# A change to a kernel

A Trainium2 kernel in Tile for eight cores. Each change is traced through the code before it is run; then its result is given, and at the end why.

## The inputs

From the reference program:

~~~python
D_MODEL = 2048
BATCH = 1
SEQ = 512
DEPTH = 1
CHUNK = 64
PLE_DIM = 256
DN_HEADS = 16
DN_HEAD_DIM = 128
DN_WIDTH = DN_HEADS * DN_HEAD_DIM
SHORT_CONV = 4
CONV_CH = D_MODEL
CONV_KERNEL = 31
N_BRANCHES = 2
EPS = 1e-6
IN_SIZES = (3 * DN_WIDTH,
            DN_WIDTH,
            DN_HEADS,
            DN_HEADS,
            2 * CONV_CH,
            CONV_CH,
            N_BRANCHES * D_MODEL)
IN_COLS = sum(IN_SIZES)
kernel_name = "hybrid_gdn_conformer_streaming_block"
_drawn_inputs = setup_float32
def setup_float32(seed: int = 0) -> dict:
    key = jax.random.key(0)
    ks = jax.random.split(key, 24)
    f32 = jnp.float32
    nrm = lambda k, shape, s: jax.random.normal(k, shape, f32) * s
    gain = lambda k, shape: 1.0 + 0.05 * jax.random.normal(k, shape, f32)
    dt = jnp.exp(jax.random.uniform(ks[7], (DEPTH, DN_HEADS), f32, np.log(1e-3), np.log(1e-1)))
    return {
        "x": nrm(ks[0], (BATCH, SEQ, D_MODEL), 1.0),
        "p": nrm(ks[1], (DEPTH, BATCH, SEQ, PLE_DIM), 1.0),
        "g_pre": gain(ks[2], (DEPTH, D_MODEL)),
        "w_in": nrm(ks[3], (DEPTH, D_MODEL, IN_COLS), D_MODEL ** -0.5),
        "b_gate": nrm(ks[4], (DEPTH, N_BRANCHES * D_MODEL), 0.02),
        "w_conv_qkv": nrm(ks[5], (DEPTH, SHORT_CONV, 3 * DN_WIDTH), SHORT_CONV ** -0.5),
        "a_log": jnp.log(jax.random.uniform(ks[6], (DEPTH, DN_HEADS), f32, 1.0, 16.0)),
        "dt_bias": dt + jnp.log(-jnp.expm1(-dt)),
        "g_dn_out": gain(ks[8], (DEPTH, DN_HEAD_DIM)),
        "w_dw": nrm(ks[9], (DEPTH, CONV_KERNEL, CONV_CH), CONV_KERNEL ** -0.5),
        "b_dw": nrm(ks[10], (DEPTH, CONV_CH), 0.02),
        "ln_g": gain(ks[11], (DEPTH, CONV_CH)),
        "ln_b": nrm(ks[12], (DEPTH, CONV_CH), 0.02),
        "w_br_a": nrm(ks[13], (DEPTH, DN_WIDTH, D_MODEL), DN_WIDTH ** -0.5),
        "w_br_b": nrm(ks[14], (DEPTH, CONV_CH, D_MODEL), CONV_CH ** -0.5),
        "w_out": nrm(ks[15], (DEPTH, D_MODEL, D_MODEL), D_MODEL ** -0.5),
        "g_post": gain(ks[16], (DEPTH, D_MODEL)),
        "w_ple_gate": nrm(ks[17], (DEPTH, D_MODEL, D_MODEL), D_MODEL ** -0.5),
        "w_ple_proj": nrm(ks[18], (DEPTH, PLE_DIM, D_MODEL), PLE_DIM ** -0.5),
        "g_ple": gain(ks[19], (DEPTH, D_MODEL)),
    }
def setup_float32(seed=0):
    import zlib
    import numpy as np
    out = dict(_drawn_inputs(seed))
    spreads = {}
    factors = {'b_gate': 8.0, 'b_dw': 4.292, 'ln_g': 3.024, 'ln_b': 8.0}
    for name, (base, spread) in spreads.items():
        noise = np.random.default_rng([zlib.crc32(name.encode()), seed]).standard_normal(out[name].shape)
        drawn = base * np.exp(spread * noise) if base else spread * noise
        out[name] = __import__('jax').numpy.asarray(drawn.astype(out[name].dtype))
    for name, factor in factors.items():
        out[name] = (out[name] * factor).astype(out[name].dtype)
    return out
def setup_inputs():
    return {k: jnp.asarray(v).astype(jnp.bfloat16) for k, v in setup_float32(0).items()}
~~~

## The kernel

This version passes the check below. Parts that the changes do not touch are left out, as marked.

~~~python
import numpy as np
import ml_dtypes
from concourse import mybir, bass
import concourse.tile as tile
from concourse.libnrt import PhysicalAddress, get_dma_mask_from_physical, logical_to_physical_core_id
BF = mybir.dt.bfloat16
F32 = mybir.dt.float32
I32 = mybir.dt.int32
ACTF = mybir.ActivationFunctionType
ALU = mybir.AluOpType
G8 = [list(range(8))]
D = 2048
S = 512
KT = 16
EPS = 1e-6
ALL = ("core_a", "core_b", "hbm")
SEG = dict(q=0, k=2048, v=4096, za=6144, b=8192, a=8208, g1=8224, g2=10272, zb=12320, ga=14368, gb=16416)
def input_shard_spec():
    return {
        "a_log": (None, ALL),
        "dt_bias": (None, ALL),
        "w_dw": (None, None, ALL),
# ... lines 23 to 33 left out
def _consts():
    i = np.arange(128)
    eye = np.eye(128)
    U = (i[:, None] <= i[None, :]).astype(np.float64)
    Mneg = np.where(i[None, :] < i[:, None], -30000.0, 0.0)
    cols = [eye, U, Mneg]
    for l in range(7):
        B = 1 << l
# ... lines 42 to 53 left out
def kernel(tc, ins, outs):
    nc = tc.nc
    out = outs[0]
    V, A, PE, PL, SP = nc.vector, nc.scalar, nc.tensor, nc.gpsimd, nc.sync
    ctab = nc.inline_tensor(_consts(), name="ctab")
    NCON = 128 * 3 + 64 * 8
    from contextlib import ExitStack
    es = ExitStack()
    with es:
        P = es.enter_context(tc.sbuf_pool(name="main", bufs=1))
        WP = es.enter_context(tc.sbuf_pool(name="wp", bufs=6))
        dl_cm = tc.sbuf_pool(name="dl", bufs=1)
        DL = dl_cm.__enter__()
        TP = es.enter_context(tc.sbuf_pool(name="tmp", bufs=2, side="right"))
        early_cm = tc.sbuf_pool(name="early", bufs=1, side="right")
        E = early_cm.__enter__()
        PA = es.enter_context(tc.psum_pool(name="pacc", bufs=2))
        PD = es.enter_context(tc.psum_pool(name="pd", bufs=6))
        def acc(name="acc"):
            return PA.tile([128, 512], F32, name=name, tag="acc")
        def pd(shape, dt=F32, name="pd"):
            return PD.tile(shape, dt, name=name, tag="pd")
        pid = nc.sync.partition_id()
        w_in = ins["w_in"]
        vr16 = P.tile([16, 128], BF, name="vr16")
        vr = P.tile([64, 256], BF, name="vr")
        V.memset(vr[:], 0.0)
        con = P.tile([128, NCON], BF, name="con")
        al = P.tile([128, 2], BF, name="al")
        dtb = P.tile([128, 2], BF, name="dtb")
        gple = P.tile([128, 256], BF, name="gple")
        gpo = P.tile([128, 256], BF, name="gpo")
        wab = P.tile([128, KT, 4], BF, name="wab")
        xt = [E.tile([128, D], BF, name=f"x{c}", tag=f"x{c}") for c in range(4)]
        def loadx(c):
            SP.dma_start(out=xt[c][:], in_=ins["x"][0, c * 128:(c + 1) * 128, :])
        def loadw(name):
            t = WP.tile([128, KT, 256], BF, name=f"w_{name}", tag="w")
            SP.dma_start(out=t[:], in_=w_in[0, :, bass.ds(pid * 256 + SEG[name], 256)].rearrange("(k p) c -> p k c", p=128))
            return t
# ... lines 94 to 99 left out
        W = {}
        W["g2"] = WP.tile([128, KT, 256], BF, name="w_g2", tag="w")
# ... lines 102 to 122 left out
        I_ = con[:, 0:128]
        U_ = con[:, 128:256]
        MN = con[:, 256:384]
        mneg = [con[:, 384 + 64 * l:384 + 64 * (l + 1)] for l in range(7)]
        mU0 = con[:, 384 + 448:384 + 512]
        st_own = P.tile([128, 8], F32, name="st_own")
        ub_own = [P.tile([128, 2, 256], BF, name=f"ubo{z}") for z in range(2)]
        oa_own = [P.tile([128, 2, 128], BF, name=f"oao{c}") for c in range(4)]
        mx_own = [P.tile([128, 2, 128], BF, name=f"mxo{c}") for c in range(4)]
        x1_own = [P.tile([128, 2, 128], BF, name=f"x1n{c}") for c in range(4)]
        s2_own = [P.tile([128, 1], F32, name=f"s2o{c}") for c in range(4)]
        s3_own = [P.tile([128, 2 if c == 3 else 1], F32, name=f"s3o{c}") for c in range(4)]
        fo_own = [P.tile([128, 256], BF, name=f"foo{c}") for c in range(4)]
        cc = {}
        def open_cc(tiles):
            cm = tc.collective(replica_groups=G8, shared_outs=[t[:] for t in tiles], sems=len(tiles))
            x = cm.__enter__()
            cc["cm"], cc["x"] = cm, x
            cc["sem"] = {id(t): x.sems[n] for n, t in enumerate(tiles)}
        def close_cc():
            cc["cm"].__exit__(None, None, None)
        def gather(dst, src):
            d, s = dst[:], src[:]
            if len(s.shape) == 3:
                d = d.rearrange("p r a b -> p r (a b)")
                s = s.rearrange("p a b -> p (a b)")
            ccx, sem = cc["x"], cc["sem"][id(dst)]
            d2 = d
            if len(d.shape) == 2:
                d2 = d.rearrange("p (r f) -> p r f", r=8)
            inc = ccx.remote_dma_broadcast_einops(d2, s, remote_sem=sem, repeat="R p f -> S p R f")
            ccx.wait_inc(sem, inc, acquire=[dst[:]])
        ones = P.tile([128, 1], BF, name="ones")
        V.memset(ones[:], 1.0)
        A.preload_act_table_set("natural_log_exp_and_others")
        gv = P.tile([128, 16], F32, name="gv")
        cv = P.tile([128, 2, 64], F32, name="cv")
        wz = E.tile([128, 512], BF, name="wz")
        V.memset(wz[:], 0.0)
        pw = acc("warm")
        def warm(n):
            for _ in range(n):
                w_ = PE.matmul(pw[:], lhsT=wz[:, 0:128], rhs=wz[:], start=True, stop=True)
            return w_
        warm(8)
        ssx = P.tile([128, 4, 2], F32, name="ssx")
        rx = P.tile([128, 4], F32, name="rx")
        hT = P.tile([128, KT, S], BF, name="hT")
        epsc = P.tile([128, 1], F32, name="epsc")
        V.memset(epsc[:], EPS)
        depsc = P.tile([128, 1], F32, name="depsc")
        V.memset(depsc[:], D * EPS)
        def after(i, j):
            tc.add_manual_dep(i.ins, j.ins.name, mybir.DependencyInfo(mybir.DependencyClass.NoSync, mybir.DependencyReason.DATA), reason="engine order")
# ... lines 177 to 179 left out
        def xstat(c):
            junk = E.tile([128, D], BF, name="junk", tag="junk", bufs=1)
            junv = E.tile([128, D], BF, name="junv", tag="junv", bufs=1)
            HX = (1088, 1280, 1024, 1216)[c]
# ... lines 184 to 186 left out
            lnv = TP.tile([128, 1], F32, name="lnv")
            ln_ = A.activation(out=lnv[:], in_=ssx[:, c, 0:1], func=ACTF.Ln, scale=1.0 / D, bias=ssx[:, c, 1:2])
            ex_ = A.activation(out=rx[:, c:c + 1], in_=lnv[:], func=ACTF.Exp, scale=-0.5)
            dg = TP.tile([128, 128], BF, name="dg")
# ... lines 191 to 209 left out
        def ghalf(nm, hf, z):
            if z == 0:
                psg2[nm, hf] = acc() if nm == "g2" else pd([128, 512])
            zs_ = slice(z * 256, z * 256 + 256)
            for kt in range(KT):
                so["pe"].append(PE.matmul(psg2[nm, hf][:, zs_], lhsT=W[nm][:, kt, hf * 128:(hf + 1) * 128], rhs=hT[:, kt, zs_], start=(kt == 0), stop=(kt == KT - 1)))
        def gchunk(hf, c, k0, k1):
            if ("g2", hf) not in psg2:
                psg2["g2", hf] = acc()
            for kt in range(k0, k1):
                so["pe"].append(PE.matmul(psg2["g2", hf][:, c * 128:c * 128 + 128], lhsT=W["g2"][:, kt, hf * 128:(hf + 1) * 128], rhs=hT[:, kt, c * 128:c * 128 + 128], start=(kt == 0), stop=(kt == KT - 1)))
# ... lines 221 to 245 left out
        NSO = len(so["pe"])
# ... lines 247 to 260 left out
        def gth(hf):
            th = E.tile([128, S], BF, name=f"th{hf}")
            th_ = A.activation(out=th[:], in_=psg2["g2", hf][:], func=ACTF.Tanh, scale=0.5)
            after(th_, ld0)
            ths.append(th)
            return th_
# ... lines 267 to 271 left out
        hbg = P.tile([128, 2, 2], F32, name="hbg")
        V.tensor_scalar(out=hbg[:], in0=cv[:, :, 12:14], scalar1=0.5, scalar2=None, op0=ALU.mult)
        hdw = P.tile([128, 2, 32], F32, name="hdw")
# ... lines 275 to 284 left out
        def proj(w, hf, halves=False):
            ps = acc()
            for z in ((0, 256), (256, 512)) if halves else ((0, 512),):
                mml.clear()
                for kt in range(KT):
                    mml.append(PE.matmul(ps[:, z[0]:z[1]], lhsT=w[:, kt, hf * 128:(hf + 1) * 128], rhs=hT[:, kt, z[0]:z[1]], start=(kt == 0), stop=(kt == KT - 1)))
            return ps
        KC = 31
        upad = DL.tile([128, 2, S + 32], BF, name="upad")
        PL.memset(upad[:, :, 0:32], 0.0)
        uc = DL.tile([128, 2, S], F32, name="uc")
        ucb = DL.tile([128, 2, S], BF, name="ucb")
        def glu(hf):
            ps1 = psg2["g1", 0] if hf == 0 else proj(W["g1"], hf)
            return V.scalar_tensor_tensor(out=upad[:, hf, 32:], in0=ths[hf][:], scalar=1.0, in1=ps1[:], op0=ALU.add, op1=ALU.mult)
# ... lines 300 to 304 left out
        ab = P.tile([128, 4, 4], F32, name="ab")
        V.tensor_copy(out=ab[:], in_=psab[:])
        alf = P.tile([128, 2], F32, name="alf")
        after(A.activation(out=alf[:], in_=al[:], func=ACTF.Exp), ld)
        dtf = P.tile([128, 2], F32, name="dtf")
        after(V.tensor_copy(out=dtf[:], in_=dtb[:]), ht_i)
        beta = P.tile([128, 8], F32, name="beta")
        gb_ = P.tile([128, 8], BF, name="gb_")
        eb = P.tile([128, 8], F32, name="eb")
        ya_ = P.tile([128, 8], F32, name="ya_")
# ... lines 315 to 319 left out
        na = P.tile([128, 8], F32, name="na")
        V.scalar_tensor_tensor(out=na[:], in0=ya_[:], scalar=-1.0, in1=ya_[:], op0=ALU.mult, op1=ALU.min)
        sp = P.tile([128, 8], F32, name="sp")
        after(A.activation(out=sp[:], in_=na[:], func=ACTF.Exp), ld)
# ... lines 324 to 333 left out
        gc = P.tile([128, 16], F32, name="gc")
        V.tensor_copy(out=gc[:], in_=psg[:])
        ngc = P.tile([128, 8], F32, name="ngc")
        V.tensor_scalar(out=ngc[:], in0=gc[:, 0:8], scalar1=-1.0, scalar2=None, op0=ALU.mult)
        glm = P.tile([128, 8], F32, name="glm")
        V.tensor_tensor(out=glm[:], in0=gc[:, 8:16], in1=gc[:, 0:8], op=ALU.subtract)
        eg = P.tile([128, 8], F32, name="eg")
        after(A.activation(out=eg[:], in_=gc[:, 0:8], func=ACTF.Exp), ld)
        egl = P.tile([128, 8], F32, name="egl")
        after(A.activation(out=egl[:], in_=gc[:, 8:16], func=ACTF.Exp), ld)
        eke = P.tile([128, 8], F32, name="eke")
        after(A.activation(out=eke[:], in_=glm[:], func=ACTF.Exp), ld)
        DT = DL.tile([128, 8, 128], BF, name="DT")
        Eg = DL.tile([128, 2, S], BF, name="Eg")
        last_exp = None
        for h in range(2):
# ... lines 350 to 354 left out
            dm = E.tile([128, 4, 128], F32, name="dm", tag="dm", bufs=1)
# ... lines 356 to 363 left out
        def rsqrt(out_, x, n, tag, E_=None):
            rq.clear()
            e = E_ or V
            y = TP.tile([128, n], F32, name="rs_y", tag=f"rsy{tag}")
            t = TP.tile([128, n], F32, name="rs_t", tag=f"rst{tag}")
# ... lines 369 to 384 left out
        ssn = P.tile([128, 16], F32, name="ssn")
        rk = P.tile([128, 8], F32, name="rk")
        bs = P.tile([128, 8], F32, name="bs")
        epq = P.tile([128, 4, 2], F32, name="epq")
# ... lines 389 to 391 left out
        for h in range(2):
            X = DL.tile([128, 4, 128], BF, name=f"X{h}")
            Y = DL.tile([128, 4, 128], BF, name=f"Y{h}")
# ... lines 395 to 399 left out
        def half(t, l, which):
            B = 1 << l
            return t[:].rearrange("p m (n two b) -> p two (m n) b", two=2, b=B)[:, which]
        def halfm(t, m, l, which):
            B = 1 << l
            return t[:, m, :].rearrange("p (n two b) -> p two n b", two=2, b=B)[:, which]
        def pview(ps, l):
            B = 1 << l
            return ps[:].rearrange("p m (n b) -> p (m n) b", b=B)
        zms = []
        def level0(h):
            N, X, Y = Ns[h], Xs[h], Ys[h]
# ... lines 412 to 414 left out
            z0 = DL.tile([128, 4, 64], BF, name="z0", tag="z0", bufs=2)
# ... lines 416 to 418 left out
            x0 = DL.tile([128, 4, 64], BF, name="x0t", tag="z0", bufs=2)
# ... lines 420 to 422 left out
        def level(l, hs):
            B = 1 << l
            nb = 64 // B
            Zl, pz = [], []
            for h in hs:
                Z = DL.tile([128, 4, 128], BF, name="Z", tag="Z", bufs=4)
# ... lines 429 to 441 left out
            for h in hs:
                X, Y, Z = Xs[h], Ys[h], Zl[hs.index(h)]
# ... lines 444 to 453 left out
        def tok(h):
# ... lines 455 to 463 left out
            vk = DL.tile([128, 4, 256], BF, name=f"vk{h}")
            Ke = DL.tile([128, 4, 128], BF, name=f"Ke{h}")
# ... lines 466 to 472 left out
        pads = [E.tile([128, S + 4], BF, name=f"pad{n}") for n in range(3)]
# ... lines 474 to 478 left out
        def qkvproj(s, nm, hf):
# ... lines 480 to 483 left out
            pc = E.tile([128, S], F32, name="pre", tag="pre", bufs=1)
# ... lines 485 to 487 left out
            t = DL.tile([128, S], BF, name=f"{nm}T{hf}", tag=f"r{nm}{hf}")
# ... lines 489 to 492 left out
        def sumsq(nm, h):
            ps = pd([128, 4])
            sq = DL.tile([128, S], BF, name="sq", tag="sq", bufs=2)
            A.activation(out=sq[:], in_=qkvT[nm, h][:], func=ACTF.Square)
            for c in range(4):
                PE.matmul(ps[:, c:c + 1], lhsT=sq[:, c * 128:(c + 1) * 128], rhs=ones[:], start=True, stop=True)
            return ps
        def frontq(h):
            V.tensor_scalar(out=epq[:, :, h], in0=sumsq("q", h)[:], scalar1=128.0 * EPS, scalar2=128.0 * EPS * EPS, op0=ALU.mult, op1=ALU.add)
        def front(h):
# ... lines 503 to 515 left out
            N = DL.tile([128, 4, 128], BF, name=f"N{h}")
# ... lines 517 to 519 left out
        def qkmat(h):
            kn, qn = qkvT["k", h], qkvT["q", h]
            psQ = pd([128, 4, 128])
            for c in range(4):
                cs = slice(c * 128, (c + 1) * 128)
                PE.matmul(psQ[:, c, :], lhsT=kn[:, cs], rhs=qn[:, cs], start=True, stop=True)
            QK = DL.tile([128, 4, 128], BF, name=f"QK{h}")
            V.tensor_tensor(out=QK[:], in0=DT[:, 4 * h:4 * h + 4, :], in1=psQ[:], op=ALU.mult)
            qd = DL.tile([128, S], BF, name=f"qd{h}")
            V.tensor_tensor(out=qd[:], in0=qn[:], in1=Eg[:, h, :], op=ALU.mult)
            hd[h]["qd"] = qd
            QKs.append(QK)
# ... lines 532 to 538 left out
        qkvproj(0, "q", 1)
        after(silus[2], padcp[3])
        frontq(0)
        level(2, [0, 1])
        qkvproj(2, "v", 0)
        qkmat(0)
        frontq(1)
        level(3, [0, 1])
        qkvproj(2, "v", 1)
        early_cm.__exit__(None, None, None)
        g1_cm = tc.sbuf_pool(name="g1", bufs=1, side="right", reuse_waits="tile")
        GP = g1_cm.__enter__()
        st_all = GP.tile([128, 8, 8], F32, name="st_all")
        ub_all = [GP.tile([128, 8, 2, 256], BF, name=f"uba{z}") for z in range(2)]
        oa_all = [GP.tile([128, 8, 2, 128], BF, name=f"oaa{c}") for c in range(4)]
        open_cc([st_all] + ub_all + oa_all)
        wpp = P.tile([128, 2, 256], BF, name="wpp")
        SP.dma_start(out=wpp[:], in_=ins["w_ple_proj"][0].rearrange("(k p) c -> p k c", p=128))
        pT_in = DL.tile([128, 4, 256], BF, name="pin")
        SP.dma_start(out=pT_in[:], in_=ins["p"][0, 0].rearrange("(c p) f -> p c f", p=128))
        xown = P.tile([128, 4, 256], BF, name="xown")
        SP.dma_start(out=xown[:], in_=ins["x"][0, :, bass.ds(pid * 256, 256)].rearrange("(c p) f -> p c f", p=128))
        W["zb"] = loadw("zb")
        W["za"] = loadw("za")
        W["ga"] = loadw("ga")
        W["gb"] = loadw("gb")
        def loadw2(name):
            t = WP.tile([128, KT, 256], BF, name=f"w_{name}", tag="w")
            SP.dma_start(out=t[:], in_=ins[name][0].rearrange("(k p) c -> p k c", p=128))
            return t
        wbra = loadw2("w_br_a")
        wbrb = loadw2("w_br_b")
        wout = loadw2("w_out")
        wpg = loadw2("w_ple_gate")
        pTT = DL.tile([128, 2, S], BF, name="pTT")
        for k in range(2):
            ps = pd([128, 4, 128], BF)
            for c in range(4):
                PE.transpose(ps[:, c, :], pT_in[:, c, k * 128:(k + 1) * 128], I_)
            A.activation(out=pTT[:, k, :], in_=ps[:].rearrange("p c t -> p (c t)"), func=ACTF.Copy)
        eh = P.tile([128, 4, 256], BF, name="eh")
        for g in range(2):
            ps = pd([128, 2, 256])
            for m in range(2):
                c = 2 * g + m
                for k in range(2):
                    PE.matmul(ps[:, m, :], lhsT=pTT[:, k, c * 128:(c + 1) * 128], rhs=wpp[:, k, :], start=(k == 0), stop=(k == 1))
            A.activation(out=eh[:, 2 * g:2 * g + 2, :], in_=ps[:], func=ACTF.Copy)
        qkmat(1)
        level(4, [0, 1])
        tok(0)
        level(5, [0, 1])
        tok(1)
        level(6, [0, 1])
        zbs = []
        for hf in range(2):
            ps = proj(W["zb"], hf)
            zb = DL.tile([128, S], BF, name=f"zb{hf}")
            after(A.activation(out=zb[:], in_=ps[:], func=ACTF.Silu), silus[2])
            zbs.append(zb)
        zs = []
        for h in range(2):
            ps = proj(W["za"], h)
            zt = P.tile([128, S], BF, name=f"zs{h}")
            A.activation(out=zt[:], in_=ps[:], func=ACTF.Silu)
            zs.append(zt)
        for h in range(2):
            X, vk = Xs[h], hd[h]["vk"]
            WU = DL.tile([128, 4, 256], BF, name=f"WU{h}")
            for g in range(2):
                ps = pd([128, 2, 256])
                for m in range(2):
                    PE.matmul(ps[:, m, :], lhsT=X[:, 2 * g + m, :], rhs=vk[:, 2 * g + m, :], start=True, stop=True)
                for m in range(2):
                    c = 2 * g + m
                    if g == 0:
                        A.activation(out=WU[:, c, :], in_=ps[:, m, :], func=ACTF.Copy, scale=bs[:, 4 * h + c:4 * h + c + 1])
                    else:
                        V.tensor_scalar(out=WU[:, c, :], in0=ps[:, m, :], scalar1=bs[:, 4 * h + c:4 * h + c + 1], scalar2=None, op0=ALU.mult)
            hd[h]["WU"] = WU
        Ss = [[None] * 4 for _ in range(2)]
        for h in range(2):
            WU, Ke, QK, qd = hd[h]["WU"], hd[h]["Ke"], QKs[h], hd[h]["qd"]
            psq = pd([128, 3, 128])
            for c in range(3):
                PE.matmul(psq[:, c, :], lhsT=Ke[:, c, :], rhs=WU[:, c, 128:256], start=True, stop=True)
            Qs = DL.tile([128, 3, 128], BF, name=f"Qs{h}")
            qs_i = A.activation(out=Qs[:], in_=psq[:], func=ACTF.Copy)
            psp = pd([128, 2, 128])
            for c in (1, 2):
                PE.matmul(psp[:, c - 1, :], lhsT=WU[:, c, 0:128], rhs=Ke[:, c, :], start=True, stop=True)
            PT = DL.tile([128, 2, 128], BF, name=f"PT{h}")
            for c in (1, 2):
                V.scalar_tensor_tensor(out=PT[:, c - 1, :], in0=I_, scalar=egl[:, 4 * h + c:4 * h + c + 1], in1=psp[:, c - 1, :], op0=ALU.mult, op1=ALU.subtract)
            psr = pd([128, 3, 128])
            for c in (1, 2, 3):
                PE.matmul(psr[:, c - 1, :], lhsT=WU[:, c, 0:128], rhs=QK[:, c, :], start=True, stop=True)
            RT = DL.tile([128, 3, 128], BF, name=f"RT{h}")
            V.tensor_tensor(out=RT[:], in0=qd[:, 128:512].rearrange("p (c t) -> p c t", c=3), in1=psr[:], op=ALU.subtract)
            Ss[h][1] = Qs[:, 0, :]
            hd[h]["RT"], hd[h]["PT"], hd[h]["Qs"] = RT, PT, Qs
        for c in (1, 2):
            for h in range(2):
                PT, Qs = hd[h]["PT"], hd[h]["Qs"]
                pS = pd([128, 128])
                PE.matmul(pS[:], lhsT=PT[:, c - 1, :], rhs=Ss[h][c], start=True, stop=True)
                sn = DL.tile([128, 128], BF, name=f"S{h}_{c}")
                sn_i = V.tensor_tensor(out=sn[:], in0=Qs[:, c, :], in1=pS[:], op=ALU.add)
                Ss[h][c + 1] = sn[:]
        pss = pd([128, 8])
        t1s, psos, t1q, oaq = [], [], [], []
        for c in range(4):
            cs = slice(c * 128, (c + 1) * 128)
            pso = pd([128, 2, 128])
            for h in range(2):
                WU, QK = hd[h]["WU"], QKs[h]
                PE.matmul(pso[:, h, :], lhsT=WU[:, c, 128:256], rhs=QK[:, c, :], start=True, stop=(c == 0))
                if c > 0:
                    PE.matmul(pso[:, h, :], lhsT=Ss[h][c], rhs=hd[h]["RT"][:, c - 1, :], start=False, stop=True)
            sqo = DL.tile([128, 2, 128], BF, name="sqo", tag="sqo", bufs=2)
            A.activation(out=sqo[:], in_=pso[:], func=ACTF.Square)
            for h in range(2):
                PE.matmul(pss[:, 2 * c + h:2 * c + h + 1], lhsT=sqo[:, h, :], rhs=ones[:], start=True, stop=True)
            psos.append(pso)
        ms = TP.tile([128, 8], F32, name="ms", tag="ms")
        V.scalar_tensor_tensor(out=ms[:], in0=pss[:], scalar=1.0 / 128, in1=epq[:].rearrange("p c h -> p (c h)"), op0=ALU.mult, op1=ALU.add)
        rob = TP.tile([128, 8], BF, name="rob", tag="rob")
        rsqrt(rob[:], ms[:], 8, "o")
        osd = list(rq)
        convs = []
        NP = 10
        for tp in range(NP):
            pr = DL.tile([128, S], F32, name="prl", tag="prl", bufs=6)
            src = upad[:, 1, 2 + tp:2 + tp + S]
            if tp == 0:
                A.activation(out=uc[:, 1, :], in_=src, func=ACTF.Identity, scale=hdw[:, 1, 0:1], bias=hdw[:, 1, 31:32])
            else:
                pr_i = A.activation(out=pr[:], in_=src, func=ACTF.Copy, scale=hdw[:, 1, tp:tp + 1])
                if tp >= 6:
                    after(pr_i, silus[0])
                PL.tensor_tensor(out=uc[:, 1, :], in0=uc[:, 1, :], in1=pr[:], op=ALU.add)
        marks = [silus[1]] * 4 + [silus[2]] * 4 + [silus[3]] * 4 + [silus[4]] * 2 + [silus[5]] * 2 + [kes[0]] * 2 + [kes[1]] * 3
        NQ = NP + len(marks)
        uc2 = DL.tile([128, S], F32, name="uc2")
        for tp, mark in zip(range(NP, NQ), marks):
            src = upad[:, 1, 2 + tp:2 + tp + S]
            pr = uc2 if tp == NP else DL.tile([128, S], F32, name="prl", tag="prl", bufs=6)
            after(A.activation(out=pr[:], in_=src, func=ACTF.Copy, scale=hdw[:, 1, tp:tp + 1]), mark)
            if tp > NP:
                PL.tensor_tensor(out=uc2[:], in0=uc2[:], in1=pr[:], op=ALU.add)
        for hf in range(2):
            if hf == 0:
                convs.append(V.tensor_scalar(out=uc[:, hf, :], in0=upad[:, hf, 2:2 + S], scalar1=hdw[:, hf, 0:1], scalar2=hdw[:, hf, 31:32], op0=ALU.mult, op1=ALU.add))
            for tp in range(1 if hf == 0 else NQ, KC):
                dst = ucb if tp == KC - 1 else uc
                convs.append(V.scalar_tensor_tensor(out=dst[:, hf, :], in0=upad[:, hf, 2 + tp:2 + tp + S], scalar=hdw[:, hf, tp:tp + 1], in1=uc[:, hf, :], op0=ALU.mult, op1=ALU.add))
        after(V.tensor_tensor(out=ucb[:, 1, :], in0=uc[:, 1, :], in1=uc2[:], op=ALU.add), sn_i)
        pst = pd([128, 8])
        squ = DL.tile([128, 2, S], BF, name="squ")
        for hf in range(2):
            squ_i = A.activation(out=squ[:, hf, :], in_=ucb[:, hf, :], func=ACTF.Square)
        for j, src in ((0, ucb), (1, squ)):
            for c in range(4):
                for hf in range(2):
                    pst_i = PE.matmul(pst[:, j * 4 + c:j * 4 + c + 1], lhsT=src[:, hf, c * 128:(c + 1) * 128], rhs=ones[:], start=(hf == 0), stop=(hf == 1))
        V.tensor_copy(out=st_own[:], in_=pst[:])
        gather(st_all, st_own)
        stt = P.tile([128, 8], F32, name="stt")
        lnq = []
        lnq.append(V.tensor_reduce(out=stt[:], in_=st_all[:].rearrange("p r s -> p s r"), axis=mybir.AxisListType.X, op=ALU.add))
        var = P.tile([128, 4], F32, name="var")
        lnq.append(V.scalar_tensor_tensor(out=var[:], in0=stt[:, 0:4], scalar=-1.0 / D, in1=stt[:, 0:4], op0=ALU.mult, op1=ALU.mult))
        lnq.append(V.tensor_tensor(out=var[:], in0=stt[:, 4:8], in1=var[:], op=ALU.add))
        lnq.append(V.scalar_tensor_tensor(out=var[:], in0=var[:], scalar=0.0, in1=depsc[:].to_broadcast([128, 4]), op0=ALU.max, op1=ALU.add))
        lny = P.tile([128, 4], F32, name="lny")
        rsqrt(lny[:], var[:], 4, "ln")
        lnq += rq
        lnr = P.tile([128, 8], F32, name="lnr")
        lnq.append(V.tensor_scalar(out=lnr[:, 0:4], in0=lny[:], scalar1=float(D) ** 0.5, scalar2=None, op0=ALU.mult))
        lnq.append(V.scalar_tensor_tensor(out=lnr[:, 4:8], in0=stt[:, 0:4], scalar=-(float(D) ** -0.5), in1=lny[:], op0=ALU.mult, op1=ALU.mult))
        lnh = P.tile([128, 2, 8], BF, name="lnh")
        lnq.append(V.tensor_copy(out=lnh[:, 0, :], in_=lnr[:]))
        ln_i = V.tensor_tensor(out=lnh[:, 1, :], in0=lnr[:], in1=lnh[:, 0, :], op=ALU.subtract)
        lnq.append(ln_i)
        for c in range(4):
            cs = slice(c * 128, (c + 1) * 128)
            t1 = DL.tile([128, 2, 128], BF, name=f"t1_{c}")
            for h in range(2):
                t1q.append(V.scalar_tensor_tensor(out=t1[:, h, :], in0=psos[c][:, h, :], scalar=cv[:, 0, 17:18], in1=zs[h][:, cs], op0=ALU.mult, op1=ALU.mult))
            t1s.append(t1)
        for c in range(4):
            psb = pd([128, 2, 128])
            for h in range(2):
                ob_i = PE.matmul(psb[:, h, :], lhsT=rob[:, 2 * c + h:2 * c + h + 1].to_broadcast([128, 128]), rhs=I_, start=True, stop=True)
                if c == 0 and h == 0:
                    ob_0 = ob_i
            oa_i = V.tensor_tensor(out=oa_own[c][:], in0=t1s[c][:], in1=psb[:], op=ALU.mult)
            oaq.append(oa_i)
            gather(oa_all[c], oa_own[c])
        L = lnq
        dq = osd + t1q[0:2] + [convs[-1]] + oaq[0:1] + t1q[2:4] + oaq[1:2] + t1q[4:6] + oaq[2:3] + t1q[6:8] + oaq[3:4] + L
        for p_, n_ in zip(dq[:-1], dq[1:]):
            after(n_, p_)
        tg = {}
        gprev = []
        for gi, nm in ((0, "ga"), (1, "gb")):
            for hf in range(2):
                ps = proj(W[nm], hf)
                if nm == "gb" and hf == 0:
                    after(ob_0, mml[15])
                if nm == "gb" and hf == 1:
                    after(mml[8], pst_i)
                if gprev:
                    after(mml[0], gprev[-1])
                gprev.append(mml[-1])
                t = P.tile([128, S], BF, name=f"t{nm}{hf}")
                gi_last = A.activation(out=t[:], in_=ps[:], func=ACTF.Tanh, scale=0.5, bias=hbg[:, hf, gi:gi + 1])
                tg[gi, hf] = t
        m1 = P.tile([128, 4, 2, 128], BF, name="m1")
        def br_a(c):
            cs = slice(c * 128, (c + 1) * 128)
            psa = pd([128, 2, 128])
            for hf in range(2):
                for kt in range(KT):
                    bra_i = PE.matmul(psa[:, hf, :], lhsT=wbra[:, kt, hf * 128:(hf + 1) * 128], rhs=oa_all[c][:, kt // 2, kt % 2, :], start=(kt == 0), stop=(kt == KT - 1))
                    if c == 0 and hf == 0 and kt == 0:
                        after(bra_i, gprev[-1])
            for hf in range(2):
                V.scalar_tensor_tensor(out=m1[:, c, hf, :], in0=tg[0, hf][:, cs], scalar=1.0, in1=psa[:, hf, :], op0=ALU.add, op1=ALU.mult)
        br_a(0)
        psA = pd([128, 4, 128])
        psB = pd([128, 4, 128])
        psBs = []
        for o, pp in ((0, psA), (4, psB)):
            for c in range(4):
                for z in range(2):
                    psBs.append(PE.matmul(pp[:, c, :], lhsT=lnh[:, z, o + c:o + c + 1].to_broadcast([128, 128]), rhs=I_, start=(z == 0), stop=(z == 1)))
        a2s = {}
        for z in range(2):
            for hf in range(2):
                zs_ = slice(256 * z, 256 * z + 256)
                a1 = DL.tile([128, 256], F32, name="a1", tag="a1", bufs=2)
                V.tensor_tensor(out=a1[:], in0=ucb[:, hf, zs_], in1=psA[:, 2 * z:2 * z + 2, :].rearrange("p c t -> p (c t)"), op=ALU.mult)
                V.tensor_tensor(out=a1[:], in0=a1[:], in1=psB[:, 2 * z:2 * z + 2, :].rearrange("p c t -> p (c t)"), op=ALU.add)
                a2 = DL.tile([128, 256], BF, name="a2", tag="a2", bufs=4)
                a2_i = A.activation(out=a2[:], in_=a1[:], func=ACTF.Silu, scale=cv[:, hf, 15:16], bias=cv[:, hf, 16:17])
                a2s[hf] = a2
            for hf in range(2):
                V.tensor_tensor(out=ub_own[z][:, hf, :], in0=a2s[hf][:], in1=zbs[hf][:, zs_], op=ALU.mult)
            gather(ub_all[z], ub_own[z])
        after(gi_last, a2_i)
        ld6 = A.preload_act_table_set("natural_log_exp_and_others")
        after(ld6, gi_last)
        after(ld6, a2_i)
        for c in range(1, 4):
            br_a(c)
        close_cc()
        dl_cm.__exit__(None, None, None)
        LP = es.enter_context(tc.sbuf_pool(name="late", bufs=1, reuse_waits="tile"))
        mx_all = [LP.tile([128, 8, 2, 128], BF, name=f"mxa{c}") for c in range(4)]
        x1_all = [LP.tile([128, 8, 2, 128], BF, name=f"x1a{c}") for c in range(4)]
        s2_all = [LP.tile([128, 8, 1], F32, name=f"s2a{c}") for c in range(4)]
        s3_all = [LP.tile([128, 8, 2 if c == 3 else 1], F32, name=f"s3a{c}") for c in range(4)]
        fo_all = [LP.tile([128, 8, 256], BF, name=f"foa{c}") for c in range(4)]
        open_cc(mx_all + x1_all + s2_all + s3_all + fo_all)
        for c in range(4):
            cs = slice(c * 128, (c + 1) * 128)
            psb = pd([128, 2, 128])
            for hf in range(2):
                for kt in range(KT):
                    PE.matmul(psb[:, hf, :], lhsT=wbrb[:, kt, hf * 128:(hf + 1) * 128], rhs=ub_all[c // 2][:, kt // 2, kt % 2, (c % 2) * 128:(c % 2) * 128 + 128], start=(kt == 0), stop=(kt == KT - 1))
            m2 = LP.tile([128, 2, 128], F32, name="m2", tag="m2", bufs=2)
            for hf in range(2):
                V.scalar_tensor_tensor(out=m2[:, hf, :], in0=tg[1, hf][:, cs], scalar=1.0, in1=psb[:, hf, :], op0=ALU.add, op1=ALU.mult)
                V.tensor_tensor(out=mx_own[c][:, hf, :], in0=m2[:, hf, :], in1=m1[:, c, hf, :], op=ALU.add)
            gather(mx_all[c], mx_own[c])
        r2 = P.tile([128, 4], F32, name="r2")
        r3 = P.tile([128, 4], F32, name="r3")
        order = {"pe": [], "v": [], "a": []}
        def seq(eng, first, last=None):
            order[eng].append((first, last if last is not None else first))
        wps, mgT, x1o, x1b, pgs, sgs, oms = {}, {}, {}, {}, {}, {}, {}
        def gemm(dst, src, w, c, k0, k1):
            for kt in range(k0, k1):
                i_ = PE.matmul(dst[:], lhsT=src[c][:, kt // 2, kt % 2, :], rhs=w[:, kt, :], start=(kt == 0), stop=(kt == KT - 1))
                if kt == k0:
                    f_ = i_
            seq("pe", f_, i_)
        def WO(c, k0, k1):
            if k0 == 0:
                wps[c] = pd([128, 256])
            gemm(wps[c], mx_all, wout, c, k0, k1)
            if k1 < KT:
                return
            jk = LP.tile([128, 256], BF, name="jk", tag="jk", bufs=2)
            seq("a", A.activation(out=jk[:], in_=wps[c][:], func=ACTF.Square, scale=0.5, accum_out=s2_own[c][:]))
            gather(s2_all[c], s2_own[c])
            mgT[c] = LP.tile([128, 256], BF, name=f"mgT{c}")
            seq("v", V.scalar_tensor_tensor(out=mgT[c][:], in0=wps[c][:], scalar=0.5, in1=gpo[:], op0=ALU.mult, op1=ALU.mult))
        def rs(dst, src, tag):
            t = TP.tile([128, 1], F32, name="fr", tag=f"fr{tag}")
            seq("v", V.tensor_reduce(out=t[:], in_=src[:].rearrange("p r s -> p (r s)"), axis=mybir.AxisListType.X, op=ALU.add))
            a_ = A.activation(out=t[:], in_=t[:], func=ACTF.Ln, scale=1.0 / D, bias=epsc[:])
            seq("a", a_, A.activation(out=dst, in_=t[:], func=ACTF.Exp, scale=-0.5))
        def R2(c):
            rs(r2[:, c:c + 1], s2_all[c], "r2")
            x1b[c] = LP.tile([128, 256], BF, name="x1b", tag="x1b", bufs=2)
            seq("v", V.scalar_tensor_tensor(out=x1b[c][:], in0=mgT[c][:], scalar=r2[:, c:c + 1], in1=xown[:, c, :], op0=ALU.mult, op1=ALU.add))
            x1o[c] = LP.tile([128, 256], F32, name=f"x1o{c}")
            seq("v", V.scalar_tensor_tensor(out=x1o[c][:], in0=mgT[c][:], scalar=r2[:, c:c + 1], in1=xown[:, c, :], op0=ALU.mult, op1=ALU.add))
        def X1(c):
            pm = pd([128, 2, 128], BF)
            for hf in range(2):
                i_ = PE.transpose(pm[:, hf, :], x1b[c][:, hf * 128:(hf + 1) * 128], I_)
                if hf == 0:
                    f_ = i_
            seq("pe", f_, i_)
            seq("a", A.activation(out=x1_own[c][:], in_=pm[:], func=ACTF.Copy))
            gather(x1_all[c], x1_own[c])
        def PMM(c, k0, k1):
            if k0 == 0:
                pgs[c] = pd([128, 256])
            gemm(pgs[c], x1_all, wpg, c, k0, k1)
        def PMMH(c, z):
            pg = pd([128, 128])
            pgs[c, z] = pg
            for kt in range(KT):
                i_ = PE.matmul(pg[:], lhsT=x1_all[c][:, kt // 2, kt % 2, :], rhs=wpg[:, kt, z * 128:(z + 1) * 128], start=(kt == 0), stop=(kt == KT - 1))
                if kt == 0:
                    f_ = i_
            seq("pe", f_, i_)
        def sg1(src, om):
            f_ = A.activation(out=om, in_=src, func=ACTF.Exp, scale=-1.0)
            A.activation(out=om, in_=om, func=ACTF.Ln, bias=1.0)
            seq("a", f_, A.activation(out=om, in_=om, func=ACTF.Exp, scale=-1.0))
        def SG1(c):
            oms[c] = LP.tile([128, 256], F32, name="om", tag="om", bufs=2)
            sg1(pgs[c][:], oms[c][:])
        def SE(c, zs=slice(0, 256), z=0):
            i_ = V.tensor_tensor(out=oms[c][:, zs], in0=oms[c][:, zs], in1=eh[:, c, zs], op=ALU.mult)
            seq("v", i_)
            jk = LP.tile([128, 256], BF, name="jk", tag="jk", bufs=2)
            seq("v", V.scalar_tensor_tensor(out=jk[:, zs], in0=oms[c][:, zs], scalar=1.0, in1=oms[c][:, zs], op0=ALU.mult, op1=ALU.mult, accum_out=s3_own[c][:, z:z + 1]))
            return i_
        def SQ3(c):
            gather(s3_all[c], s3_own[c])
        def GP(c):
            sgs[c] = LP.tile([128, 256], F32, name=f"sg{c}")
            seq("v", V.tensor_tensor(out=sgs[c][:], in0=oms[c][:], in1=gple[:], op=ALU.mult))
        def R3(c):
            rs(r3[:, c:c + 1], s3_all[c], "r3")
        def FO(c):
            seq("v", V.scalar_tensor_tensor(out=fo_own[c][:], in0=sgs[c][:], scalar=r3[:, c:c + 1], in1=x1o[c][:], op0=ALU.mult, op1=ALU.add))
        def FOG(c):
            dst, src = fo_all[c], fo_own[c]
            if c < 2:
                gather(dst, src)
                return
            ccx, sem = cc["x"], cc["sem"][id(dst)]
            for arm in tc.SwitchCoreId([mybir.EngineType.Pool, mybir.EngineType.SP], n=128):
                me = arm.logical % 8
                phys = [logical_to_physical_core_id(arm.logical - me + r, 0, trn_type="TRN2") for r in range(8)]
                masks = [get_dma_mask_from_physical(p_, phys[0]) for p_ in phys]
                pa = PhysicalAddress.from_phys(phys[0])
                if me != 0:
                    ccx.remote_dma_fused([bass.RemoteDMATransfer(dma_engine_mask=masks[me], srcs=[src[:]], dsts=[bass.Dst(dst[:, me, :], rid=pa.rid, pnc=pa.pnc, write_sem=sem.sem)])])
                else:
                    ccx.wait_inc(sem, sum(bin(m_).count("1") for m_ in masks[1:]), acquire=[dst[:]])
                    SP.dma_start(out=out[0, c * 128:(c + 1) * 128, 0:256], in_=src[:])
                    SP.dma_start(out=out[0, c * 128:(c + 1) * 128, 256:], in_=dst[:, 1:8, :].rearrange("p r f -> p (r f)"))
        def ST(cs_, dep):
            for arm in tc.SwitchCoreId([mybir.EngineType.SP], n=128):
                if arm.logical % 8 == 0:
                    for c in cs_:
                        o_ = SP.dma_start(out=out[0, c * 128:(c + 1) * 128, :], in_=fo_all[c][:].rearrange("p r f -> p (r f)"))
                        if c == 0:
                            tc.add_manual_dep(o_.ins, dep.ins.name, mybir.DependencyInfo(mybir.DependencyClass.Sync, mybir.DependencyReason.DATA), reason="let the small exchange go first")
        KS = 6
        WO(0, 0, KT)
        R2(0)
        WO(1, 0, KT)
        WO(2, 0, KS)
        X1(0)
        R2(1)
        WO(2, KS, KT)
        WO(3, 0, KS)
        X1(1)
        R2(2)
        WO(3, KS, KT)
        PMM(0, 0, KS)
        X1(2)
        R2(3)
        PMM(0, KS, KT)
        SG1(0)
        PMM(1, 0, KS)
        X1(3)
        SE(0)
        SQ3(0)
        GP(0)
        PMM(1, KS, KT)
        for c in (1, 2):
            SG1(c)
            R3(c - 1)
            SE(c)
            SQ3(c)
            FO(c - 1)
            FOG(c - 1)
            GP(c)
            if c == 1:
                PMM(2, 0, KT)
        PMMH(3, 0)
        PMMH(3, 1)
        oms[3] = LP.tile([128, 256], F32, name="om", tag="om", bufs=2)
        za_, zb_ = slice(0, 128), slice(128, 256)
        sg1(pgs[3, 0][:], oms[3][:, za_])
        SE(3, za_, 0)
        sg1(pgs[3, 1][:], oms[3][:, zb_])
        R3(2)
        dep = SE(3, zb_, 1)
        SQ3(3)
        ST((0, 1), dep)
        FO(2)
        FOG(2)
        GP(3)
        R3(3)
        FO(3)
        FOG(3)
        for eng in order:
            o = order[eng]
            for (f0, l0), (f1, l1) in zip(o[:-1], o[1:]):
                after(f1, l0)
        close_cc()
        g1_cm.__exit__(None, None, None)
~~~

## The check

Each version is built for the chip and then run in the instruction-level simulator with its race detector on. The run must end, and the outputs must be finite and agree with the reference within bounds. A version can fail by a data race, a semaphore race, a deadlock, NaN or inf, wrong values, a read of memory that it has not written, or a refusal by the build. The simulator fills memory that was never written with NaN and refuses most reads of bytes that still belong to an earlier tile. Tile gives a tile its slot at its first write; tiles of one tag take their slots in the order in which the code first writes them, while other ready work may be reordered; a deadlock over slots is found when the kernel is built.

## Change 1, to the kernel above

~~~diff
--- before.py
+++ after.py
@@ -736,7 +736,7 @@
             oaq.append(oa_i)
             gather(oa_all[c], oa_own[c])
         L = lnq
-        dq = osd + t1q[0:2] + [convs[-1]] + oaq[0:1] + t1q[2:4] + oaq[1:2] + t1q[4:6] + oaq[2:3] + t1q[6:8] + oaq[3:4] + L
+        dq = osd + t1q[0:2] + oaq[0:1] + t1q[2:4] + oaq[1:2] + [convs[-1]] + t1q[4:6] + oaq[2:3] + t1q[6:8] + oaq[3:4] + L
         for p_, n_ in zip(dq[:-1], dq[1:]):
             after(n_, p_)
         tg = {}
~~~

### Trace

1. The single hunk edits the Python list `dq`. `[convs[-1]]` leaves the place between `t1q[0:2]` and `oaq[0:1]` and goes between `oaq[1:2]` and `t1q[4:6]`. No shape, slice, bank, semaphore or operand changes. Touched are the NoSync edges made by `after(n_, p_)` and, through them, the schedule of Vector instructions that use tiles `ucb`, `uc`, `oa_own`, `t1_c` and PSUM tag `pd`.

2. Which instruction is `convs[-1]`? `marks` has 4+4+4+2+2+2+3 = 21 entries, so `NQ = 10 + 21 = 31`, and `KC = 31`. For hf 0, `convs` gets the tap 0 `tensor_scalar` and taps 1 to 30. For hf 1, `range(NQ, KC)` is `range(31, 31)` and adds nothing. Therefore `convs[-1]` is hf 0, tp 30, with `dst = ucb`: the only writer of `ucb[:, 0, :]`. The hf 1 half is written by the separate `V.tensor_tensor(out=ucb[:, 1, :], ...)`, which is not in `dq`.

3. Direction of the edges: `after(i, j)` makes `i` follow `j`, and the zip passes (next, previous). The old chain was osd, t1q0, t1q1, convs[-1], oaq0, t1q2, t1q3, oaq1, t1q4 and so on. The new chain is osd, t1q0, t1q1, oaq0, t1q2, t1q3, oaq1, convs[-1], t1q4, t1q5, oaq2, t1q6, t1q7, oaq3, then `lnq`. So the writer of `ucb[:, 0, :]` now waits for oaq0 and oaq1.

4. What does oaq0 need? It is `V.tensor_tensor(out=oa_own[c][:], in0=t1s[c][:], in1=psb[:], op=ALU.mult)` with c = 0. `psb = pd([128, 2, 128])` carries tag `pd`, and its first write is `ob_0`, the matmul on `rob` and `I_`. `rob` comes from `rsqrt`, whose list `osd` heads the chain, and t1s[0] comes from t1q0 and t1q1. None of these reads `ucb`, so the data operands alone form no loop.

5. Does the slot order of tag `pd` add one? The pool has `bufs=6`. In code order the first writes are: pso0, pss, pso1, pso2, pso3, then `pst`, then psb0, psb1, psb2, psb3. Six tiles stand before psb0. The one just before it is `pst`, first written by the matmul with j = 0, c = 0, hf = 0: `lhsT=src[:, hf, c * 128:(c + 1) * 128]`, with src = `ucb`, so it reads `ucb[:, 0, 0:128]`.

6. Following the loop: tiles of one tag are first written in the order of the code, so psb0's first write `ob_0` comes after the first write of `pst`. That write reads `ucb[:, 0, 0:128]` and waits for convs[-1]. By the moved edge convs[-1] waits for oaq1, which follows oaq0. oaq0 reads psb0 and waits for `ob_0`. The cycle is ob_0, pst, convs[-1], oaq1, oaq0, ob_0.

7. Could a free slot break it? pss frees its slot once `ms` is computed, and pso0 frees its own after t1q0 and t1q1, so slots do exist for psb0. The loop does not rest on a shortage: it rests on the order of first writes, and `pst` cannot take its turn. Reordering other ready work does not help either, because every member of the loop is unready.

8. Did the old order have the same loop? There convs[-1] followed only t1q1, whose inputs are psos[0], `cv` and zs[1]. All are produced without psb0 or `pst`. So convs[-1] ran, `pst` was written, psb0 followed, and oaq0 came next. The old place closed the dependency; the new place opens the cycle.

9. Other edges nearby: `after(ob_0, mml[15])` and `after(mml[8], pst_i)` order the `gb` projections on TensorE. The second places the rest of gb half 1 after `pst_i`, so it too would stand still, but it adds no earlier fault. `gather(st_all, st_own)` and `lnq` stand downstream and never start. `_consts`, `rsqrt` and the other partly omitted helpers do not bear on the loop.

10. Weighing: no operand, space, race or value fault appears, and the stored arithmetic is unchanged. The cycle holds on every schedule that keeps the tag's order of first writes. The forecast is a deadlock over the `pd` slots, found when the kernel is built.

Verdict before the run: it deadlocks (chance of passing: 4 in 100).

### Result

The version deadlocked.

~~~text
concourse.bass_interp.DeadlockException: Deadlock detected!
Core 0, ins I-1625, InstTensorScalarPtr from kernel.py::694 deadlocked waiting for instruction I-1694, InstTensorTensor from kernel.py::735 to start in instruction I-1625
Core 0, ins I-1629, InstActivation from kernel.py::699 deadlocked waiting for instruction I-1625, InstTensorScalarPtr from kernel.py::694 to complete in instruction I-1629
Core 0, ins I-1631, InstMatmult from kernel.py::703 deadlocked waiting for instruction I-1625, InstTensorScalarPtr from kernel.py::694 to complete in instruction I-1631
Core 0, ins I-1632, InstMatmult from kernel.py::703 deadlocked waiting for instruction I-1631, InstMatmult from kernel.py::703 to start in instruction I-1632
Core 0, ins I-1633, InstMatmult from kernel.py::703 deadlocked waiting for instruction I-1625, InstTensorScalarPtr from kernel.py::694 to complete in instruction I-1633
Core 0, ins I-1633, InstMatmult from kernel.py::703 deadlocked waiting for instruction I-1632, InstMatmult from kernel.py::703 to start in instruction I-1633
Core 0, ins I-1635, InstMatmult from kernel.py::703 deadlocked waiti
~~~

## Trying a fix

Step 6 found it: I-1625 (line 694) is `convs[-1]`, I-1694 (line 735) is `oaq[1]`, and I-1631 (line 703) is a `pst` matmul; the cut message omits `ob_0`. The repair tried here writes the `psb` tiles before `pst`; moving their loops keeps the new `dq`.

~~~diff
--- before.py
+++ after.py
@@ -694,4 +694,19 @@
                 convs.append(V.scalar_tensor_tensor(out=dst[:, hf, :], in0=upad[:, hf, 2 + tp:2 + tp + S], scalar=hdw[:, hf, tp:tp + 1], in1=uc[:, hf, :], op0=ALU.mult, op1=ALU.add))
         after(V.tensor_tensor(out=ucb[:, 1, :], in0=uc[:, 1, :], in1=uc2[:], op=ALU.add), sn_i)
+        for c in range(4):
+            cs = slice(c * 128, (c + 1) * 128)
+            t1 = DL.tile([128, 2, 128], BF, name=f"t1_{c}")
+            for h in range(2):
+                t1q.append(V.scalar_tensor_tensor(out=t1[:, h, :], in0=psos[c][:, h, :], scalar=cv[:, 0, 17:18], in1=zs[h][:, cs], op0=ALU.mult, op1=ALU.mult))
+            t1s.append(t1)
+        for c in range(4):
+            psb = pd([128, 2, 128])
+            for h in range(2):
+                ob_i = PE.matmul(psb[:, h, :], lhsT=rob[:, 2 * c + h:2 * c + h + 1].to_broadcast([128, 128]), rhs=I_, start=True, stop=True)
+                if c == 0 and h == 0:
+                    ob_0 = ob_i
+            oa_i = V.tensor_tensor(out=oa_own[c][:], in0=t1s[c][:], in1=psb[:], op=ALU.mult)
+            oaq.append(oa_i)
+            gather(oa_all[c], oa_own[c])
         pst = pd([128, 8])
         squ = DL.tile([128, 2, S], BF, name="squ")
@@ -721,19 +736,4 @@
         ln_i = V.tensor_tensor(out=lnh[:, 1, :], in0=lnr[:], in1=lnh[:, 0, :], op=ALU.subtract)
         lnq.append(ln_i)
-        for c in range(4):
-            cs = slice(c * 128, (c + 1) * 128)
-            t1 = DL.tile([128, 2, 128], BF, name=f"t1_{c}")
-            for h in range(2):
-                t1q.append(V.scalar_tensor_tensor(out=t1[:, h, :], in0=psos[c][:, h, :], scalar=cv[:, 0, 17:18], in1=zs[h][:, cs], op0=ALU.mult, op1=ALU.mult))
-            t1s.append(t1)
-        for c in range(4):
-            psb = pd([128, 2, 128])
-            for h in range(2):
-                ob_i = PE.matmul(psb[:, h, :], lhsT=rob[:, 2 * c + h:2 * c + h + 1].to_broadcast([128, 128]), rhs=I_, start=True, stop=True)
-                if c == 0 and h == 0:
-                    ob_0 = ob_i
-            oa_i = V.tensor_tensor(out=oa_own[c][:], in0=t1s[c][:], in1=psb[:], op=ALU.mult)
-            oaq.append(oa_i)
-            gather(oa_all[c], oa_own[c])
         L = lnq
         dq = osd + t1q[0:2] + oaq[0:1] + t1q[2:4] + oaq[1:2] + [convs[-1]] + t1q[4:6] + oaq[2:3] + t1q[6:8] + oaq[3:4] + L
~~~

The four psb tiles are now written before pst, so oaq[0] and oaq[1] need nothing from convs[-1]. The six pd slots suffice: pss, pso0 and pso1 free three for psb1 to psb3, and oaq[0] can free one for pst. Neither after(ob_0, mml[15]) nor after(mml[8], pst_i) closes a loop. The risk left is the new order of the oa and st gathers, which use separate semaphores. A pass is likely. Chance of passing: 84 in 100.

The patched version passed the check.

The pass confirms that writing the four `psb` tiles before `pst` cures the fault with the new `dq` kept, in the check; the patched version was not run on a chip. Only psb0 and psb1 had to come first. The first write of `pst` now also follows those of psb2 and psb3. Through `ob_0` and `after(ob_0, mml[15])` it also follows the last matmul of `gb` half 0, which it did not have to follow before change 1. Moving only the first two is another place, not run.

## Why change 1 failed

The deciding rule is the check's stated one: tiles of one tag are first written in the order in which the code writes them. An entry placed in front of `convs[-1]` may therefore not need a `pd` tile whose first write stands behind that of `pst`. Before the change, only `osd` and two `t1q` entries stood in front of it, and they use no `psb` tile, so that order of the tiles was harmless.

On a chip. The build stops while the instructions are being ordered, so no program exists and nothing reaches a chip.

The trace in hindsight. Step 6 decided it, resting on the instruction identified in step 2 and the tag order in step 5. The message confirms that `convs[-1]` waits for an `oa_i` multiply and that `pst` waits for `convs[-1]`. The leg from `pst` to `ob_0` is not in the printed message; the pass of the patched version, which reverses that order and leaves the new `dq` alone, bears it out. Step 4 takes the partly left-out `rsqrt` to read only its arguments; no leg of the loop rests on left-out lines.

To carry over. When an entry of a manual order chain is moved later, list what waits for that instruction, including tiles of the same pool tag first written after its consumer's tile, and check that none of these feeds an entry now placed in front of it.
